# A change to a kernel

A Trainium2 kernel in raw Bass. Each change is traced through the code before it is run; then its result is given, and at the end why.

## The inputs

From the reference program:

~~~python
D_MODEL = 1024
BATCH = 1
SEQ = 512
DEPTH = 1
D_MIX = D_MODEL
D_LRU = D_MIX // 2
LRU_BLOCKS = 8
LRU_BLOCK = D_LRU // LRU_BLOCKS
CONV_WIDTH = 4
LRU_C = 8.0
N_HEADS = 8
N_KV_HEADS = 2
GQA_GROUP = N_HEADS // N_KV_HEADS
HEAD_DIM = (D_MIX - D_LRU) // N_HEADS
D_ATTN = N_HEADS * HEAD_DIM
WINDOW = 128
BLOCK_Q = 128
D_FF = 2816
RMS_EPS = 1e-6
D_IN = 2 * D_LRU + (N_HEADS + 2 * N_KV_HEADS) * HEAD_DIM
MASK_VALUE = -1e30
DEPTH_2 = 2
GRID_W = 64
CTX_LEN = 256
N_MIXERS = 4
D_FF_2 = -(-8 * D_MODEL // (3 * 256)) * 256
DEEPNORM_ALPHA = (2 * DEPTH_2) ** 0.25
DEEPNORM_BETA = (8 * DEPTH_2) ** -0.25
LN_EPS = 1e-5
ROPE_BASE = 10000.0
CHUNK = 64
NEG_INF = -1e30
RET_HEADS = 4
RET_DK = D_MODEL // RET_HEADS
RET_DV = 2 * RET_DK
NA_HEADS = 16
NA_DH = D_MODEL // NA_HEADS
NA_WIN_ROWS = 8
NA_WIN_COLS = 16
NA_QBLOCK_W = 16
NA_BAND_W = NA_QBLOCK_W + NA_WIN_COLS
MLA_HEADS = 16
MLA_NOPE = 64
MLA_ROPE = 32
MLA_V = 64
MLA_Q_LORA = 512
MLA_KV_LORA = 256
MLA_QBLOCK = 128
def setup_inputs(seed=0):
    out = dict(first_inputs(seed))
    for name, value in second_inputs(seed + 1).items():
        if name != "x":
            out[name + "_2"] = value
    return out
def setup_inputs(seed=0):
    import zlib
    import numpy as np
    out = dict(_drawn_inputs(seed))
    spreads = {}
    factors = {'b_rg': 23.322,
     'b_ig': 8.0,
     'ffn2_post_g': 3.373,
     'ada_b_2': 5.858,
     'ln_g_2': 2.856,
     'ln_b_2': 2.764,
     'na_rpb_2': 64.0}
    for name, (base, spread) in spreads.items():
        noise = np.random.default_rng([zlib.crc32(name.encode()), seed]).standard_normal(out[name].shape)
        drawn = base * np.exp(spread * noise) if base else spread * noise
        out[name] = __import__('jax').numpy.asarray(drawn.astype(out[name].dtype))
    for name, factor in factors.items():
        out[name] = (out[name] * factor).astype(out[name].dtype)
    return out
~~~

## The kernel

This version passes the check below. Parts that the changes do not touch are left out, as marked.

~~~python
import itertools
import numpy as np
from contextlib import ExitStack
import concourse.bass as bass
from concourse import mybir
ALU = mybir.AluOpType
ACT = mybir.ActivationFunctionType
F32 = mybir.dt.float32
F32R = mybir.dt.float32r
P = 128
L = 512
LC = 256
# ... lines 13 to 24 left out
SEG1 = ((0, 512),)
SEG2 = ((0, 512), (512, 256))
# ... lines 27 to 42 left out
    POFF[_name] = _n
    _n += _w
NPAR = _n
# ... lines 46 to 53 stand in the diff
VSTART = {0: 0, 128: 1, 256: 2, 384: 3, 64: 4, 192: 5, 320: 6}
class Signal:
    def __init__(self, sem, step):
        self.sem, self.step, self.n, self.when = sem, step, 0, {}
    def of(self, *keys):
        self.n += self.step
        for k in keys:
            self.when[k] = self.n
        return self.sem, self.step
# ... lines 63 to 73 left out
class Lane:
    def __init__(self, engine, board):
        self.engine, self.board, self.passed = engine, board, {}
    def wait_ge(self, name, key):
        if not self.board.real:
            return
        s = self.board[name]
        v = s.when[key]
        if self.passed.get(name, 0) < v:
            self.passed[name] = v
            self.engine.wait_ge(s.sem, v)
# ... lines 85 to 92 left out
def schedule():
    items, weights, release = [], [], {}
    owner, turn, chains = {}, {}, {}
    slots, ra, gate_slot = {}, {"a": 0, "b": 0}, {}
    state = {"hid_free": [], "misc_free": [], "h_free": [], "acc_free": []}
    bank6 = (0, 1, 2, 3, 4, 5)
    def put(kind, **kw):
        items.append(Work(kind=kind, id=len(items), **kw))
        return items[-1]
    def bank(some=bank6):
# ... lines 103 to 105 left out
    def seat(b, signal, key):
        before = owner.get(b, [])
        owner[b] = [(signal, key)]
        return before
    def tmp(which, n):
# ... lines 111 to 113 left out
        keys = [(which, i + k) for k in range(w)]
        return (0 if which == "a" else 1024) + i * 256, [e for k in keys for e in slots.get(k, [])], keys
    def free(keys, *events):
        for k in keys:
            slots[k] = list(events)
    def step(s):
        wait = next(chains[s][1], None)
# ... lines 121 to 138 left out
    def over(j, signal, key):
# ... lines 140 to 185 left out
    def rows(srcs, ver, after, key, dest, order=(4, 5, 0, 1, 2, 3), pairs=False):
# ... lines 187 to 207 left out
    def sum_add(inst, s, c, tile, ready, square, after=()):
        it = put("sum", inst=inst, s=s, c=c, tile=tile, ready=ready, square=square, after=list(after), off=0)
# ... lines 210 to 214 left out
        sum_add(inst, s, j, tile, ready, square, state["acc_free"] if first <= j < first + 2 else ())
# ... lines 216 to 220 left out
    def root(inst, s, eps, b, before):
# ... lines 222 to 224 left out
        off, after, keys = tmp("b", 256)
# ... lines 226 to 242 left out
    def mod_send(c, s, ready, after):
        off, free_before, keys = tmp("a", 256)
# ... lines 245 to 267 left out
        before = seat(b, "ln_t", (inst, 7, s))
# ... lines 269 to 311 left out
        done = itertools.count()
# ... lines 313 to 384 left out
    def first_mixer():
        pro = state["misc_free"]
        put("mix_setup", after=pro)
        put("mix_pad", after=pro)
        def scaled(name, dst, by=None):
# ... lines 390 to 400 left out
        def recurrences():
            th = {}
            for c in range(4):
                off, after, keys = tmp("a" if c < 2 else "b", L)
# ... lines 405 to 446 left out
        def scores(i):
            n, kv = divmod(i, 2)
            b0 = (0, 2)[i % 2]
            before = [owner.get(b0, []), owner.get(b0 + 1, [])]
            owner[b0] = owner[b0 + 1] = [("drain_dve", ("att", i))]
            put("att_scores", i=i, n=n, kv=kv, b0=b0, before=before, after=att[("s", i % 3)])
        def turn_weights(i):
            KT = 1 if i < 2 else 2
            put("att_turn", i=i, KT=KT, before=[seat(4 + kt, "drain_act", ("att", i, kt)) for kt in range(KT)],
                after=att[("p", i % 2)])
            att[("s", i % 3)] = [("att_ps", ("turn", i, KT - 1))]
        def attend(i):
            n, kv = divmod(i, 2)
            put("att_out", i=i, n=n, kv=kv, KT=1 if i < 2 else 2, before=seat(6, "drain_dve", ("att_o", n, kv)), after=pro + lru_over)
            att[("p", i % 2)] = [("att_ps", ("out", i))]
        def norm_queries(n):
            off, after, keys = tmp("a", L)
# ... lines 464 to 466 left out
        def norm_lru():
            offs = []
            for c in range(4):
                off, after, keys = tmp("a", L)
# ... lines 471 to 518 left out
    def retention():
        pro = state["misc_free"]
        put("ret_setup", after=pro)
        ov = {"qk": pro, "v": pro, "oc": pro, "p": [[], []], "st": pro, "g": pro}
# ... lines 523 to 530 left out
        for h in range(4):
# ... lines 532 to 559 left out
            for t0, n, tiles in ((512, 256, (4, 5)), (0, 512, (0, 1, 2, 3, 4, 5))):
                def score(i, t0=t0, n=n, tiles=tiles):
                    kt, b = tiles[i], (4, 5)[i % 2]
# ... lines 563 to 580 left out
                bb = 6 if t0 == 0 else 7
# ... lines 582 to 593 left out
            ov["st"] = [("ret_ps", ("s", h, 0, 5)), ("drain_dve", ("ret_p", h, 0, 5)), ("drain_dve", ("ret_p", h, 0, 4))]
# ... lines 595 to 603 left out
            ov["g"] = [("ret_lo", (h, t, 3)) for t in (512, 0)]
            state["acc_free"] = ov["g"]
# ... lines 606 to 609 left out
            done = columns([(("ret_o", j2, h), (2, 512), 4, ("yr", h), outs(j2)) for j2 in range(4)],
                           SUB2 if h == 3 else SEG2, batch=4 if h == 3 else 1)
            state["hid_free"] = [done]
        state["misc_free"] = ov["g"] + ov["v"] + ov["qk"] + ov["st"] + ov["oc"]
    def columns_qk(k, w, h, post):
        j = block(("ret_qk", w * 8 + h * 2 + k), (SLOT,))
        for t0, n in SEG2:
            force_tokens(t0, n)
            b = bank()
            g = put("mm", w=j, base=0, nk=DC, src=("h", 4), t0=t0, n=n, bank=b, po=0,
                    before=seat(b, "drain_act" if t0 == 512 else "drain_dve", len(items)))
            tick(DC * (n + 32) / 800)
            post(g)
# ... lines 623 to 638 stand in the diff
            def k_post(g, c, half=half):
# ... lines 640 to 682 stand in the diff
                s = g.t0 // 256
                put("na_o", j=j, s=s, g=g.id, bank=g.bank, t0=g.t0, n=g.n, after=ov["q"])
                summed("l10", s, j, "x", [("drain_dve", ("l10", j, s))], False, chain)
            return post
        put("move_x")
        last = columns([(("na_o", j), (SLOT,), DC, ("yn",), [(0, "drain_dve", o_post(j))]) for j in range(DC)], SUB1, batch=4)
        state["hid_free"] = [last]
# ... lines 690 to 711 left out
    ffn("f3", "gu3", "dn3", PARTS2, SEG2, SUB2, SUB3, 5, lambda pi: ("drain_dve", g3), None, only_ada)
# ... lines 713 to 721 left out
    for it in items:
        if it.kind in ("prep", "ada"):
# ... lines 724 to 728 left out
class Tiles:
    def __init__(self, sb, ps):
        self.X, self.H, self.HID = sb("x", [P, 6144], F32), sb("h", [P, 12288], F32R), sb("hid", [P, 8192], F32R)
        self.WHI, self.WLO = sb("whi", [P, NH, SLOT], F32R), sb("wlo", [P, NH, SLOT], F32R)
        self.RAW, self.M = sb("raw", [P, NR, SLOT], F32), sb("misc", [P, 14976], F32)
        self.TMP, self.PAR, self.CON = sb("tmp", [P, 2840], F32), sb("par", [P, NPAR], F32), sb("con", [P, 386], F32)
        self.MOD, self.ST, self.PS = sb("mod", [P, 264], F32), sb("st", [P, 8], F32), ps("ps", [P, 8, 512], F32)
        self.ident, self.one1024, self.one512 = self.CON[:, 0:128], self.CON[:, 128:256], self.CON[:, 256:384]
# ... lines 737 to 747 left out
    def hid(self, half, k, pitch, t0, n):
        o = half * 4096 + k * pitch + t0
        return self.HID[:, o:o + n]
    def at(self, o, n):
        return self.M[:, o:o + n]
# ... lines 753 to 774 left out
    def cond(self, who):
        return self.M[:, COND + who * 1024:COND + (who + 1) * 1024]
    def xl(self, c, o, n):
        return self.M[:, MX + c * 515 + o:MX + c * 515 + o + n]
    def msm(self, o, n):
        return self.M[:, MSM + o:MSM + o + n]
    def att_w(self, i, nk):
        buf = (self.M[:, MS:MS + 1024], self.M[:, MS + 1024:MS + 2048], self.TMP[:, 1024:2048])[i % 3]
        return buf[:, 0:4 * nk].rearrange("p (g k) -> p g k", g=4)
    def att_t(self, i, kt):
        return self.M[:, MP + (i % 2) * 1024 + kt * 512:MP + (i % 2) * 1024 + (kt + 1) * 512]
    def att_o(self, n):
        return self.M[:, MO:MO + 2048].rearrange("p (g t) -> p g t", g=4)[:, :, n * P:(n + 1) * P]
    def qk(self, w, k, t0, n):
# ... lines 789 to 798 stand in the diff
    if t0 == 0 and kt < 4:
        return "ret_ll", 384 - 128 * kt
    if t0 == 0:
        return "ret_gs", 128 - 128 * (kt - 4)
    return "ret_ll", 384 - 128 * (kt - 4)
def lo_of(j):
    return "lo_pool" if j % 2 else "lo_dve"
def sync_program(e, w, S, m, dram, items, loads):
    loaded = [0]
    def ring(upto):
        while loaded[0] < min(upto, len(loads)):
# ... lines 810 to 819 left out
            if it.kind == "ada":
                e.dma_start(m.RAW[:, r % NR, :], dram["ada"][it.layer, it.c]).then_inc(*S[f"d_ring{r % NR}"].of(r))
# ... lines 822 to 825 left out
            e.dma_start(dst, weight_source(dram, it.src)).then_inc(*S[f"d_ring{r % NR}"].of(r))
    for it in items:
        if it.kind == "setup":
            e.dma_start(m.PAR[:, :], dram["params"]).then_inc(*S["d_par"].of("par"))
            e.dma_start(m.CON[:, :], dram["consts"]).then_inc(*S["d_par"].of("all"))
            x_all = m.X[:, :].rearrange("p (c t) -> p c t", c=DC)
            for s in range(2):
                e.dma_start(x_all[:, :, s * 256:(s + 1) * 256],
                            dram["x"].rearrange("c p t -> p c t")[:, :, s * 256:(s + 1) * 256]).then_inc(*S[f"d_xh{s}"].of(0))
                ring(s + 1)
        elif it.kind in ("prep", "ada"):
            ring(it.raw + NR)
        elif it.kind == "cond":
            for ev in it.after:
                w.wait_ge(*ev)
            e.dma_start(m.M[:, COND:COND + 2048], dram["cond"]).then_inc(*S["d_cond"].of(it.turn))
        elif it.kind == "ctx_load":
            e.dma_start(m.x(it.c, 512, 256), dram["ctx"][it.c]).then_inc(*S[f"d_xc{it.c}"].of(0))
        elif it.kind == "mix_setup":
            for ev in it.after:
                w.wait_ge(*ev)
            e.dma_start(m.at(MBD, 1024), dram["gates"]).then_inc(*S["d_misc"].of("gates"))
            e.dma_start(m.at(MMASK, 256), dram["mask1"]).then_inc(*S["d_misc"].of("mask1"))
        elif it.kind == "ret_setup":
            for ev in it.after:
                w.wait_ge(*ev)
            e.dma_start(m.at(RDI, 1152), dram["dist"]).then_inc(*S["d_misc"].of("dist"))
            e.dma_start(m.at(RCS, 1024), dram["rope"]).then_inc(*S["d_misc"].of("rope"))
        elif it.kind == "na_setup":
            for ev in it.after:
                w.wait_ge(*ev)
            e.dma_start(m.at(NMSK, 768), dram["mask2"]).then_inc(*S["d_misc"].of("mask2"))
        elif it.kind == "na_shift":
            for ev in it.after:
                w.wait_ge(*ev)
            for i, s in enumerate((4, 5, 6)):
                w.wait_ge("drain_act", (("na_v", it.half), i))
                w.wait_ge("drain_act", (("na_v", it.half), i + 1))
                e.dma_start(m.M[0:64, NVV + s * 512:NVV + (s + 1) * 512],
# ... lines 865 to 874 stand in the diff
                        m.x(it.c, it.s * 256, 256, True)).then_inc(*S["d_out"].of((it.c, it.s)))
    w.wait_ge("d_out", (DC - 1, 1))
def tensor_program(e, w, S, m, items):
    def products(out, whi, wlo, xhi, xlo, first, last, shared=False):
        e.matmul(out, whi, xlo, start=first, stop=False, skip_group_check=shared)
        e.matmul(out, wlo, xhi, start=False, stop=False, skip_group_check=shared)
        return e.matmul(out, whi, xhi, start=False, stop=last, skip_group_check=shared)
    def wait_all(events):
        for ev in events:
            w.wait_ge(*ev)
# ... lines 885 to 888 left out
        kind = it.src[0]
# ... lines 890 to 909 left out
    def mm(it):
# ... lines 911 to 913 left out
        for k in range(it.nk):
# ... lines 915 to 918 left out
            done = products(out, m.WHI[:, slot, o:o + P], m.WLO[:, slot, o:o + P], xhi, xlo, k == 0, k == it.nk - 1)
        done.then_inc(*S["ps"].of(it.id))
    def step(it):
        k = it.k
        xhi, xlo = moving(it, k)
        for g in it.groups:
# ... lines 925 to 928 left out
            done = products(m.ps(g), m.WHI[:, slot, k * P:(k + 1) * P], m.WLO[:, slot, k * P:(k + 1) * P], xhi, xlo,
# ... lines 930 to 932 left out
    def rows(it):
# ... lines 934 to 936 left out
        for g in it.groups:
# ... lines 938 to 940 left out
            done = products(m.PS[:, g.bank, :], m.h(0, k, g.tt * P, P), m.h(1, k, g.tt * P, P),
# ... lines 942 to 950 left out
        e.matmul(out, m.one1024, m.acc(it.s, 6), start=True, stop=False)
        w.wait_ge("acc", (it.inst, it.s, 7))
        e.matmul(out, m.one1024, m.acc(it.s, 7), start=False, stop=True).then_inc(*S["ps"].of(("mean", it.inst, it.s)))
    def root_sum(it):
        w.wait_ge("acc", (it.inst, it.s, 7))
        wait_all(it.before)
        for i in range(2):
            for c in (6, 7):
                done = e.matmul(m.PS[:, it.bank, i:i + 1], m.acc(it.s, c)[:, i * P:(i + 1) * P], m.one1024[:, 0:1],
                                start=c == 6, stop=c == 7, skip_group_check=True)
        done.then_inc(*S["ps"].of(("root", it.inst, it.s)))
    def root_row(it):
        w.wait_ge("root_dve", ("diag", it.inst, it.s))
        for i in range(2):
            done = e.matmul(m.root_row(it.bank)[:, i * P:(i + 1) * P], m.one1024, m.tmp(it.off + i * P, P), start=True, stop=True,
                            skip_group_check=True)
# ... lines 967 to 973 left out
    def v_turn(it):
        w.wait_ge("drain_dve", (("v",), 0))
        wait_all(it.before)
        for tt in range(4):
            done = e.transpose(m.PS[:, it.bank, tt * P:(tt + 1) * P], m.at(MGA + 1536 + tt * P, P), m.ident)
        done.then_inc(*S["att_ps"].of("v"))
    def att_scores(it):
        nk = P if it.n == 0 else 2 * P
        k0 = it.n * P - (nk - P)
        pp = slice(it.kv * 64, it.kv * 64 + 64)
        w.wait_ge("drain_dve", (("k",), 0))
        for g in range(4):
# ... lines 986 to 988 left out
            done = e.matmul(m.PS[:, it.b0 + g // 2, (g % 2) * 256:(g % 2) * 256 + nk],
# ... lines 990 to 992 left out
    def att_turn(it):
        s = m.att_w(it.i, it.KT * P)
        for kt in range(it.KT):
            wait_all(it.before[kt])
            for g in range(4):
# ... lines 998 to 1001 left out
                done = e.transpose(m.PS[:, 4 + kt, g * P:(g + 1) * P], s[:, g, kt * P:(kt + 1) * P], m.ident)
            done.then_inc(*S["att_ps"].of(("turn", it.i, kt)))
    def att_out(it):
        pp = slice(it.kv * 64, it.kv * 64 + 64)
        w.wait_ge("drain_act", "v_turn")
        wait_all(it.before)
        for kt in range(it.KT):
            tt = it.n - (it.KT - 1) + kt
            w.wait_ge("drain_act", ("att", it.i, kt))
            done = e.matmul(m.PS[pp, 6, :], m.at(MV + tt * P + it.kv * 64, 64), m.att_t(it.i, kt),
                            start=kt == 0, stop=kt == it.KT - 1)
        done.then_inc(*S["att_ps"].of(("out", it.i)))
    def att_norm(it):
# ... lines 1015 to 1017 left out
        for g in range(4):
            done = e.matmul(m.PS[:, 7, 0:P], m.one512, sq[:, g, :], start=g == 0, stop=g == 3)
        done.then_inc(*S["att_ps"].of(("norm", it.n)))
    def lru_sq(it):
        w.wait_ge("lru_act", ("ysq", it.c))
        wait_all(it.before)
        e.matmul(m.PS[:, 7, :], m.one512, m.tmp(it.off, L), start=it.c == 0, stop=it.c == 3).then_inc(*S["lru_ps"].of(it.c))
    def ret_score(it):
        for k in range(2):
# ... lines 1027 to 1036 left out
            done = e.matmul(m.PS[:, it.bank, 0:it.n], m.qk(1, k, it.kt * P, P), m.qk(0, k, it.t0, it.n), start=k == 0, stop=k == 1)
        done.then_inc(*S["ret_ps"].of(("s", it.h, it.t0, it.i)))
    def ret_value(it):
        pw = m.at(RPA + (it.i % 2) * 512, it.n)
        w.wait_ge("drain_dve", ("ret_p", it.h, it.t0, it.i))
        w.wait_ge("drain_act", (("ret_v", it.h), it.kt))
        for c in range(4):
            wait_all(it.before[c])
            done = e.matmul(m.PS[:, c, 0:it.n], m.at(RVV + it.kt * 512 + c * P, P), pw, start=it.i == 0, stop=it.last)
            if it.last or c == 3:
                done.then_inc(*S["ret_ps"].of(("v", it.h, it.t0, it.i, c)))
    def ret_finish(it):
        wait_all(it.before)
        w.wait_ge("ret_dve", ("sa", it.h, it.t0))
        e.matmul(m.PS[:, it.bank, 0:it.n], m.one512, m.tmp(it.offs[0], it.n), start=True, stop=False)
        w.wait_ge("ret_pool", ("sb", it.h, it.t0))
# ... lines 1053 to 1089 stand in the diff
            "na_turn": na_turn, "na_attend": na_attend, "step": step, "mean": mean, "root_sum": root_sum, "root_row": root_row}
    w.wait_ge("d_par", "all")
    for it in items:
        if it.kind in part:
            part[it.kind](it)
def scalar_program(e, w, S, m, items, release):
    moved = [False]
    def wait_all(events):
        for ev in events:
            w.wait_ge(*ev)
    def cond(it):
        w.wait_ge("d_cond", it.turn)
        e.activation(m.M[:, COND:COND + 2048], m.M[:, COND:COND + 2048], ACT.Silu).then_inc(*S["cond"].of(it.turn))
    def prep(it):
# ... lines 1104 to 1108 left out
        e.copy(m.WHI[:, j % NH, 0:n], m.RAW[:, it.raw % NR, 0:n]).then_inc(*S["hi"].of(j))
    def sums(it):
# ... lines 1111 to 1113 left out
        key = (it.inst, it.s, it.c)
        wait_all(it.ready)
        wait_all(it.after)
        if it.c < 2:
            e.activation(m.acc(it.s, it.c), src, ACT.Square).then_inc(*S["acc_act"].of(key))
# ... lines 1119 to 1129 left out
    def mod_send(it):
        who, x = it.s // 2, m.x(it.c, it.s * 256, 256)
        scale, bias = m.mod(0, who, 1, it.c), m.mod(0, who, 0, it.c)
# ... lines 1133 to 1135 left out
        e.activation(m.tmp(it.off, 256), x, ACT.Identity, scale=scale, bias=bias).then_inc(*S["h_full"].of((4, it.c, it.s)))
# ... lines 1137 to 1142 left out
    def ln_send(it):
        t = m.x(it.c, it.s * 256, 256, moved[0])
        scale, bias = m.mod(it.layer, it.who, it.g + 1, it.c), m.behind(it.idx, it.c)
# ... lines 1146 to 1148 left out
        e.activation(m.tmp(it.uoff, 256), t, ACT.Identity, scale=scale, bias=bias).then_inc(*S["h_full"].of((it.ver, it.c, it.s)))
        wait_all(it.after)
        src = t.rearrange("p (r c) -> p r c", c=64) if it.permute else t
        e.activation(m.h_part(0, it.c, it.s, it.permute), src, ACT.Identity, scale=scale, bias=bias).then_inc(
            *S["h_hi"].of((it.ver, it.c, it.s)))
# ... lines 1154 to 1161 left out
        e.activation(x, x, ACT.Identity, bias=m.par("ln_b", 24 + it.c)).then_inc(*S["x_out"].of(("l11", it.c, it.s)))
# ... lines 1163 to 1170 left out
            e.activation(s, m.ps(it), ACT.Silu).then_inc(*S["drain_act"].of(it.g, ("gate", *it.key)))
# ... lines 1172 to 1179 left out
            e.copy(m.f(it.j, it.t0, it.n), m.ps(it)).then_inc(*S["drain_act"].of(it.g, *it.fs))
# ... lines 1181 to 1188 left out
    def lru_gate(it):
        w.wait_ge("lru_ps", ("gate", it.c, it.gi))
        dst, bias = ((m.at(MP + it.c * 512, 512), "b_rg"), (m.at(MS + it.c * 512, 512), "b_ig"))[it.gi]
# ... lines 1192 to 1213 left out
    def att_scores(it):
        s, o = m.att_w(it.i, P if it.n == 0 else 2 * P), 48 + (it.i % 3) * 24
        nm, es, total = m.msm(o + 4, 4), m.msm(o + 8, 4), m.msm(o + 12, 4)
# ... lines 1217 to 1223 left out
        for kt in range(it.KT):
# ... lines 1225 to 1256 left out
        e.copy(m.f(it.j, it.t0, it.n), m.ps(it)).then_inc(*S["drain_act"].of(it.g, ("mix_o", it.j, it.s)))
# ... lines 1258 to 1277 left out
    def ret_copy(it):
        for c in range(4):
            w.wait_ge("ret_ps", ("v", it.h, it.t0, it.last, c))
            wait_all(it.after)
            e.copy(m.ret_o(c, it.t0, it.n), m.PS[:, c, 0:it.n]).then_inc(*S["drain_act"].of(("ret_o", it.h, it.t0, c)))
        for c in range(4):
            w.wait_ge("drain_act", ("ret_o", it.h, it.t0, c))
            wait_all(it.slots[c])
            e.activation(m.tmp(it.offs[c], it.n), m.ret_o(c, it.t0, it.n), ACT.Square).then_inc(*S["ret_act"].of(("sq", it.h, it.t0, c)))
    def ret_finish(it):
# ... lines 1288 to 1290 left out
        e.activation(m.rs(t0, n), m.PS[:, it.bank, 0:n], ACT.Sqrt, bias=m.eps[RMS_EPS]).then_inc(*S["drain_act"].of(("ret_rs", h, t0)))
        for c in range(4):
            w.wait_ge("ret_y", (h, t0, c))
            wait_all(it.over)
            e.copy(m.hid(0, c, 768, t0, n), m.at(RGG + c * 768 + t0, n)).then_inc(*S["ret_act"].of(("hi", h, t0, c)))
    def na_q(it):
        w.wait_ge("ps", it.g)
        wait_all(it.after)
        e.mul(m.at(NQ + it.c * 512, 512), m.PS[:, it.bank, :], 0.125).then_inc(*S["drain_act"].of(it.g, ("na_q", it.half, it.c)))
    def na_k(it):
        w.wait_ge("ps", it.g)
        wait_all(it.after)
# ... lines 1303 to 1321 stand in the diff
            "ln_send": ln_send, "ln_out": ln_out, "store": store, "gate": gate, "up": up, "down_f": down_f, "rows_copy": rows_copy, "mix_lambda": mix_lambda,
            "lru_gate": lru_gate, "rec_a": rec_a, "rec_b": rec_b, "rec_d": rec_d, "rec_f": rec_f, "v_turn": v_turn,
            "att_scores": att_scores, "att_turn": att_turn, "att_norm": att_norm, "lru_sq": lru_sq, "lru_rs": lru_rs,
            "lru_out": lru_out, "mix_o": mix_o, "ret_setup": ret_setup, "ret_decay": ret_decay, "qk_ctx": qk_ctx, "ret_g": ret_g,
            "ret_copy": ret_copy, "ret_finish": ret_finish, "na_q": na_q, "na_k": na_k, "na_scores": na_scores,
            "na_turn": na_turn, "na_attend": na_attend, "move_x": move_x}
    w.wait_ge("d_par", "all")
    for it in items:
        if it.kind in part:
            part[it.kind](it)
def vector_program(e, w, S, m, items, release):
    moved = [False]
    def wait_all(events):
        for ev in events:
            w.wait_ge(*ev)
# ... lines 1337 to 1341 left out
    def prep(it):
        j = it.j
        if j % 2 == 0:
# ... lines 1345 to 1347 left out
            e.tensor_tensor(m.WLO[:, j % NH, 0:n], m.RAW[:, it.raw % NR, 0:n], m.WHI[:, j % NH, 0:n], ALU.subtract).then_inc(*S["lo_dve"].of(j))
    def sums(it):
        if it.c < 2:
            return
        acc, key = m.acc(it.s, it.c), (it.inst, it.s, it.c)
# ... lines 1353 to 1367 left out
    def root_diag(it):
# ... lines 1369 to 1373 left out
        for i in range(2):
            done = e.tensor_scalar(m.tmp(it.off + i * P, P), m.ident, r[:, i:i + 1], scale, ALU.mult, ALU.mult)
# ... lines 1376 to 1453 left out
            e.tensor_tensor(s, m.ps(it), m.rs(it.t0, it.n), ALU.mult).then_inc(*S["drain_dve"].of(it.g))
# ... lines 1455 to 1472 left out
        for key in it.f_before:
            w.wait_ge("drain_act" if it.pi == 1 else "drain_dve", key)
        e.tensor_tensor(f, f, m.ps(it), ALU.add).then_inc(*S["drain_dve"].of(it.g, *it.fs))
# ... lines 1476 to 1517 left out
    def scaled(it):
# ... lines 1519 to 1523 left out
        if it.by is None:
            done = e.tensor_tensor(dst, src, rs, ALU.mult)
        else:
            done = e.scalar_tensor_tensor(out=dst, in0=src, scalar=it.by, in1=rs, op0=ALU.mult, op1=ALU.mult)
# ... lines 1528 to 1555 left out
    def att_scores(it):
        nk, i = (P if it.n == 0 else 2 * P), it.i
        s, o = m.att_w(i, nk), 48 + (i % 3) * 24
        mx, nm, es, total, rec = (m.msm(o + 4 * j, 4) for j in range(5))
# ... lines 1560 to 1576 left out
    def att_out(it):
        pp = slice(it.kv * 64, it.kv * 64 + 64)
# ... lines 1579 to 1622 left out
    def qk_rope(it):
# ... lines 1624 to 1626 left out
        for half in range(2):
# ... lines 1628 to 1631 left out
            e.tensor_tensor(u, m.PS[:, it.b0, :], s1, ALU.mult).then_inc(*S["drain_dve"].of(it.g0))
            w.wait_ge("ps", it.g)
            wait_all(it.slots[half * 2 + 1])
            e.tensor_tensor(v, m.PS[:, it.bank, :], s2, ALU.mult).then_inc(*S["drain_dve"].of(it.g))
            w.wait_ge("drain_dve", it.g)
            wait_all(it.after)
            e.tensor_tensor(m.qk(wq, half, 0, 512), u, v, ALU.subtract if half == 0 else ALU.add).then_inc(*S["qk"].of((h, wq, half)))
# ... lines 1639 to 1646 left out
    def ret_copy(it):
        w.wait_ge("ret_act", ("sq", it.h, it.t0, 1))
        a = m.tmp(it.offs[0], it.n)
        e.tensor_tensor(a, a, m.tmp(it.offs[1], it.n), ALU.add).then_inc(*S["ret_dve"].of(("sa", it.h, it.t0)))
    def ret_finish(it):
        h, t0, n, rs = it.h, it.t0, it.n, m.rs(it.t0, it.n)
        w.wait_ge("drain_act", ("ret_rs", h, t0))
        e.reciprocal(rs, rs).then_inc(*S["ret_dve"].of(("rs", h, t0)))
        w.wait_ge("ret_dve", ("rs", h, t0))
        for c in range(5):
# ... lines 1657 to 1662 left out
            if c > 0:
                k = c - 1
                w.wait_ge("ret_act", ("hi", h, t0, k))
# ... lines 1666 to 1690 stand in the diff
        w.wait_ge("ps", it.g)
        for s in range(2):
            w.wait_ge("x_out", ("l01", it.j, s))
        wait_all(it.after)
        e.scalar_tensor_tensor(out=x.rearrange("p (c r) -> p c r", r=8), in0=m.PS[:, it.bank, 0:it.n].rearrange("p (c r) -> p c r", r=8),
                               scalar=m.mod(1, 0, 2, it.j), in1=old, op0=ALU.mult, op1=ALU.add).then_inc(
            *S["drain_dve"].of(it.g, ("l10", it.j, it.s)))
    def move_x(it):
        moved[0] = True
    part = {"setup": setup, "prep": prep, "sum": sums, "root_diag": root_diag, "rs_copy": rs_copy, "mean": mean, "rms_send": rms_send,
            "mod_send": mod_send, "norm_apply": norm_apply, "norm_add": norm_add, "ln_apply": ln_apply, "ln_send": ln_send, "ada": ada, "ada_add": ada_add, "gate": gate, "up": up,
# ... lines 1702 to 1708 stand in the diff
            part[it.kind](it)
def gpsimd_program(e, w, S, m, items, release):
    moved = [False]
    def wait_all(events):
        for ev in events:
            w.wait_ge(*ev)
    def prep(it):
        j = it.j
        if j % 2 == 1:
# ... lines 1718 to 1720 left out
            e.tensor_tensor(m.WLO[:, j % NH, 0:n], m.RAW[:, it.raw % NR, 0:n], m.WHI[:, j % NH, 0:n], ALU.subtract).then_inc(*S["lo_pool"].of(j))
    def gate(it):
        if it.scaled:
            s = m.at(GATE + it.slot * 512, it.n)
            w.wait_ge("silu", it.key)
            e.tensor_tensor(s, s, m.rs(it.t0, it.n), ALU.mult).then_inc(
                *S["gate_pool"].of(it.key, *((it.f, "rs", h) for h in halves(it.t0, it.n))))
    def rec_a(it):
        u = m.at(MS + it.c * 512, L)
        w.wait_ge("drain_act", ("lru_gate", it.c, 1))
        e.tensor_tensor(u, u, m.at(MO + it.c * 512, L), ALU.mult).then_inc(*S["lru_pool"].of(("u1", it.c)))
    def rec_g(it):
        g = m.at(MGA + it.c * 512, L)
# ... lines 1734 to 1741 left out
    def lru_out(it):
        w.wait_ge("lru_act", ("yhi", it.c))
        wait_all(it.over)
        e.tensor_tensor(m.hid(1, it.c, 512, 0, L), m.at(MGA + it.c * 512, L), m.hid(0, it.c, 512, 0, L), ALU.subtract).then_inc(*S["y_lo_pool"].of(it.c))
    def ret_copy(it):
        w.wait_ge("ret_act", ("sq", it.h, it.t0, 3))
        a = m.tmp(it.offs[2], it.n)
# ... lines 1749 to 1762 stand in the diff
            "att_scores": att_scores, "lru_out": lru_out, "ret_copy": ret_copy, "na_setup": na_setup, "na_bias": na_bias, "move_x": move_x}
    w.wait_ge("d_par", "all")
    for it in items:
        if it.kind in part:
            part[it.kind](it)
def weight_source(dram, name):
    kind, *at = name
    if kind in ("dn1", "dn2", "dn3", "dn4"):
        j, c0, size = at
        if isinstance(j, tuple):
            return dram[kind][j[0]:j[1] + 1, :, c0 * P:(c0 + size) * P].rearrange("a p n -> p a n")
        return dram[kind][j][:, c0 * P:(c0 + size) * P]
    if kind in ("ret_v", "na_v"):
        return dram[kind][at[0], at[1]]
    if kind == "ret_o":
        j2, h = at
        return dram["ret_o"][j2 * 2:j2 * 2 + 2, :, h * 512:(h + 1) * 512].rearrange("a p n -> p a n")
    return dram[kind][at[0]]
def build_program(nc, ins, out):
    with ExitStack() as ctx:
        m = Tiles(lambda name, shape, dt: ctx.enter_context(nc.sbuf_tensor("t_" + name, shape, dt)),
                  lambda name, shape, dt: ctx.enter_context(nc.psum_tensor(name, shape, dt)))
        S = Board(lambda name: ctx.enter_context(nc.semaphore(name)))
        dram = dict(ins)
# ... lines 1787 to 1880 left out
def kernel(**inputs):
# ... lines 1882 to 1885 left out
    ins = {k: nc.dram_tensor("in_" + k, v.shape, F32, kind="ExternalInput").ap() for k, v in arrays.items()}
# ... lines 1887 to 1891 left out
~~~

## The check

Each version is built for the chip and then run in the instruction-level simulator with its race detector on. The run must end, and the outputs must be finite and agree with the reference within bounds. A version can fail by a data race, a semaphore race, a deadlock, NaN or inf, wrong values, a read of memory that it has not written, or a refusal by the build. The simulator fills memory that was never written with NaN and refuses most reads of bytes that still belong to an earlier tile.

## Change 1, to the kernel above

~~~diff
--- before.py
+++ after.py
@@ -46,8 +46,8 @@
 MQ, MK, MV, MS, MP, MO, MX = 0, 2048, 2560, 3072, 5120, 7168, 9216
 MBD, MMASK, MGA, MSM = 11280, 12304, 12560, 14608
 RQK, ROC, RVV, RPA, RST, RDI, RCS, RGG = 0, 3072, 4096, 7168, 8192, 9728, 10880, 11904
-NQ, NK_, NVV, NSA, NPT, NBM, NSM = 0, 2048, 5120, 9728, 10752, 11776, 14900
-NSTRIP, NMSK = NBM + 1536, NBM + 1536 + 384
+NQ, NK_, NVV, NSA, NBM, NZERO, NMSK, NSM = 0, 2048, 5120, 9728, 10752, 12288, 13696, 14900
+NSTRIP = (12544, 12928, 13312, 14464)
 BAND0 = (0, 64, 192, 256)
 BKIND = (0, 1, 1, 2)
 BOFF = (16, 8, 0)
@@ -623,16 +623,22 @@
         over(j, "ps", g.id)
     def neighbourhood():
         pro = state["misc_free"]
-        ov = {"q": pro, "k": pro, "v": pro, "s": [pro, pro, [e for k in range(4) for e in slots[("a", k)]]],
-              "p": [pro, pro], "bm": [], "strip": []}
+        ov = {"q": pro, "k": pro, "v": pro}
         vslot = lambda tt: tt if tt < 4 else tt + 3
+        weights_free, turned_free, bias_free, strip_free = {}, {}, {}, {}
         for half in range(2):
             rows([("na_v", half, blk) for blk in range(4)], 6, ov["v"], ("na_v", half), lambda tt: NVV + vslot(tt) * 512,
                  (0, 1, 2, 3, 4, 5), half == 0)
             if half == 0:
                 late = pro + [("ps", ("root", "l01v", 2))]
                 put("na_setup", after=late)
-                ov["bm"], ov["strip"] = [("bm", "zero")], late
+                for k in range(6):
+                    weights_free[k] = pro if k < 2 else [e for ab in "ab" for i in range(4) for e in slots.get((ab, i), [])]
+                for k in range(4):
+                    turned_free[k] = [("h_hi", (6, 7, 2))]
+                    strip_free[k] = late
+                for k in range(6):
+                    bias_free[k] = late
             put("na_shift", half=half, after=ov["v"])
             def q_post(g, c, half=half):
                 put("na_q", half=half, c=c, g=g.id, bank=g.bank, after=ov["q"])
@@ -640,43 +646,66 @@
                 put("na_k", half=half, c=c, g=g.id, bank=g.bank, t0=g.t0, n=g.n, after=ov["k"])
             def q_and_k(c, half=half):
                 columns([(("na_qk", half * 4 + c), (SLOT,), DC, ("h", 6),
-                          [(0, "drain_act", lambda g: q_post(g, c))])], SEG1, banks=(5, 6, 7))
+                          [(0, "drain_act", lambda g: q_post(g, c))])], SEG1, banks=(6, 7))
                 last_h = columns([(("na_qk", 8 + half * 4 + c), (SLOT,), DC, ("h", 6),
-                                   [(0, "drain_act", lambda g: k_post(g, c))])], SEG2, banks=(5, 6, 7))
+                                   [(0, "drain_act", lambda g: k_post(g, c))])], SEG2, banks=(6, 7))
                 state["h_free"] = [last_h]
-            def scores(i, half=half):
-                hh, b = divmod(i, 4)
-                if b == 0:
-                    put("na_bias", half=half, hh=hh, strip=ov["strip"], bm=ov["bm"])
-                    ov["strip"] = [("bm", (half, hh, 2))]
-                bb = (0, 1)[i % 2]
-                put("na_scores", half=half, i=i, hh=hh, b=b, bank=bb, before=seat(bb, "drain_dve", ("na_s", half, i)), after=ov["s"][i % 3])
-                if b == 3:
-                    ov["bm"] = [("drain_dve", ("na_s", half, i))]
-            def turn_weights(i, half=half):
-                bb = (2, 3)[i % 2]
-                put("na_turn", half=half, i=i, bank=bb, before=seat(bb, "drain_act", ("na_t", half, i)), after=ov["p"][i % 2])
-                ov["s"][i % 3] = [("na_ps", ("t", half, i))]
-            def attend(i, half=half):
-                hh, b = divmod(i, 4)
-                ob = (4, 5)[(hh // 2) % 2]
-                before = seat(ob, "drain_dve", ("na_y", half, hh // 2)) if b == 0 and hh % 2 == 0 else []
-                put("na_attend", half=half, i=i, hh=hh, b=b, bank=ob, before=before, over=state["hid_free"],
+            def strips(c, half=half):
+                at = [c % 2 * 2 + hd for hd in range(2)]
+                put("na_strip", half=half, c=c, at=at, after=[strip_free[k] for k in at])
+                for k in at:
+                    strip_free[k] = [("bm", (half, c, 2, k % 2))]
+            def bias(c, y, half=half):
+                put("na_bias", half=half, c=c, y=y, at=[c % 2 * 2 + hd for hd in range(2)], after=[bias_free[y * 2 + hd] for hd in range(2)])
+            def scores(p, half=half):
+                c, b = divmod(p, 4)
+                at = [p % 3 * 2 + hd for hd in range(2)]
+                put("na_scores", half=half, p=p, c=c, b=b, at=at, after=[weights_free[k] for k in at],
+                    before=[seat(hd, "drain_dve", ("na_s", half, p, hd)) for hd in range(2)])
+                for hd in range(2):
+                    bias_free[BKIND[b] * 2 + hd] = [("drain_dve", ("na_s", half, p, hd))]
+            def weights_of(p, half=half):
+                put("na_probs", half=half, p=p, at=[p % 3 * 2 + hd for hd in range(2)])
+            def turn_weights(p, half=half):
+                at, to = [p % 3 * 2 + hd for hd in range(2)], [p % 2 * 2 + hd for hd in range(2)]
+                put("na_turn", half=half, p=p, at=at, to=to, after=[turned_free[k] for k in to],
+                    before=[seat(2 + hd, "drain_act", ("na_t", half, p, hd)) for hd in range(2)])
+                for hd in range(2):
+                    weights_free[at[hd]] = [("na_ps", ("t", half, p, hd))]
+            def attend(p, half=half):
+                c, b = divmod(p, 4)
+                to = [p % 2 * 2 + hd for hd in range(2)]
+                before = [seat(4 + hd, "drain_dve", ("na_yh", half, c, hd)) if b == 0 else [] for hd in range(2)]
+                put("na_attend", half=half, p=p, c=c, b=b, to=to, before=before, over=state["hid_free"],
                     tiles=(VSTART[BAND0[b]], VSTART[BAND0[b] + 128], 7, 8))
-                ov["p"][i % 2] = [("na_ps", ("o", half, i))]
-            for i in range(32 + 3):
-                if i < 4:
-                    q_and_k(i)
-                if i < 32:
-                    scores(i)
-                if 0 <= i - 2 < 32:
-                    turn_weights(i - 2)
-                if i - 3 >= 0:
-                    attend(i - 3)
-            free([("a", k) for k in range(4)], *ov["s"][2])
-            ov["q"] = ov["k"] = [("na_ps", ("s", half, 31))]
-            ov["v"] = [("na_ps", ("o", half, 31))]
-        state["acc_free"] = ov["bm"] + ov["strip"] + [("d_misc", "mask2")]
+                for k in to:
+                    turned_free[k] = [("na_ps", ("o", half, p))]
+            strips(0)
+            for y in range(3):
+                bias(0, y)
+            for p in range(16 + 3):
+                if p < 4:
+                    q_and_k(p)
+                if p < 16:
+                    c, b = divmod(p, 4)
+                    scores(p)
+                    if c < 3 and b < 2:
+                        (strips, lambda c: bias(c, 0))[b](c + 1)
+                    if c < 3 and b == 3:
+                        bias(c + 1, 1)
+                    if c > 0 and b == 0:
+                        bias(c, 2)
+                if 0 <= p - 1 < 16:
+                    weights_of(p - 1)
+                if 0 <= p - 2 < 16:
+                    turn_weights(p - 2)
+                if p - 3 >= 0:
+                    attend(p - 3)
+            ov["q"] = ov["k"] = [("na_ps", ("s", half, 15, 1))]
+            ov["v"] = [("na_ps", ("o", half, 15))]
+        free([(ab, i) for ab in "ab" for i in range(4)], ("na_ps", ("t", 1, 15, 1)))
+        bm = [("drain_dve", ("na_s", 1, 15, hd)) for hd in range(2)] + [("bm", (1, 3, 2, 1))]
+        state["acc_free"] = bm + [("d_misc", "mask2")]
         chain = lambda s: layer_norm_chain(s, "l10", 2, lambda c, s: [("drain_dve", ("l10", c, s))], after_ln("l10", 7, 2, 1, 3), True)
         def o_post(j):
             def post(g):
@@ -789,10 +818,15 @@
         return self.M[:, RQK + (w * 2 + k) * 768 + t0:RQK + (w * 2 + k) * 768 + t0 + n]
     def ret_o(self, c, t0, n):
         return self.M[:, ROC + c * 256:ROC + (c + 1) * 256] if t0 == 512 else self.M[:, RQK + c * 512:RQK + c * 512 + n]
-    def na_w(self, i):
-        return (self.M[:, NSA:NSA + 512], self.M[:, NSA + 512:NSA + 1024], self.TMP[:, 0:512])[i % 3]
-    def na_t(self, i):
-        return self.M[:, NPT + (i % 2) * 512:NPT + (i % 2) * 512 + 512]
+    def na_w(self, k):
+        return self.M[:, NSA + k * 512:NSA + (k + 1) * 512] if k < 2 else self.TMP[:, (k - 2) * 512:(k - 1) * 512]
+    def na_t(self, k):
+        return self.X[:, k * 1536:(k + 1) * 1536].rearrange("p (a t) -> p a t", a=2)[:, :, 512:768]
+    def na_b(self, y, hd):
+        o = NBM + (y * 2 + hd) * 256
+        return self.M[:, o:o + 2 * (NZERO - o)].rearrange("p (a t) -> p a t", a=2)[:, :, 0:256]
+    def na_small(self, k, i):
+        return self.M[:, NSM + k * 4 + i:NSM + k * 4 + i + 1]
 def halves(t0, n):
     return range(t0 // 256, -(-(t0 + n) // 256))
 def decay_event(t0, kt):
@@ -865,10 +899,12 @@
                             m.M[64:128, NVV + i * 512:NVV + (i + 1) * 512]).then_inc(*S["d_vs"].of((it.half, i, 0)))
                 e.dma_start(m.M[64:128, NVV + s * 512:NVV + (s + 1) * 512],
                             m.M[0:64, NVV + (i + 1) * 512:NVV + (i + 2) * 512]).then_inc(*S["d_vs"].of((it.half, i, 1)))
-        elif it.kind == "na_bias":
-            for ev in it.strip:
-                w.wait_ge(*ev)
-            e.dma_start(m.at(NSTRIP, 384), dram["rpb"][it.half * 8 + it.hh]).then_inc(*S["d_strip"].of((it.half, it.hh)))
+        elif it.kind == "na_strip":
+            for hd in range(2):
+                for ev in it.after[hd]:
+                    w.wait_ge(*ev)
+                e.dma_start(m.at(NSTRIP[it.at[hd]], 384), dram["rpb"][it.half * 8 + it.c * 2 + hd]).then_inc(
+                    *S[f"d_strip{it.at[hd]}"].of((it.half, it.c)))
         elif it.kind == "store":
             w.wait_ge("x_out", ("l11", it.c, it.s))
             e.dma_start(dram["out"][it.c][:, it.s * 256:(it.s + 1) * 256],
@@ -1053,37 +1089,43 @@
         e.matmul(m.PS[:, it.bank, 0:it.n], m.one512, m.tmp(it.offs[2], it.n), start=False, stop=True).then_inc(
             *S["ret_ps"].of(("ms", it.h, it.t0)))
     def na_scores(it):
-        c, pp = it.hh // 2, slice((it.hh % 2) * 64, (it.hh % 2) * 64 + 64)
-        q = m.M[pp, NQ + c * 512 + it.b * P:NQ + c * 512 + (it.b + 1) * P]
-        k = NK_ + c * 768
-        w.wait_ge("drain_act", ("na_q", it.half, c))
-        w.wait_ge("drain_act", ("na_k", it.half, c, 0))
-        wait_all(it.before)
-        e.matmul(m.PS[:, it.bank, 0:256], q, m.M[pp, k + BAND0[it.b]:k + BAND0[it.b] + 256], start=True, stop=True, skip_group_check=True)
-        w.wait_ge("drain_act", ("na_k", it.half, c, 512))
-        e.matmul(m.PS[:, it.bank, 256:512], q, m.M[pp, k + 512:k + 768], start=True, stop=True, skip_group_check=True).then_inc(
-            *S["na_ps"].of(("s", it.half, it.i)))
+        q, k = NQ + it.c * 512 + it.b * P, NK_ + it.c * 768
+        w.wait_ge("drain_act", ("na_q", it.half, it.c))
+        w.wait_ge("drain_act", ("na_k", it.half, it.c, 0))
+        w.wait_ge("drain_act", ("na_k", it.half, it.c, 512))
+        for hd in range(2):
+            wait_all(it.before[hd])
+        for o, keys in ((0, k + BAND0[it.b]), (256, k + 512)):
+            for hd in range(2):
+                pp = slice(hd * 64, hd * 64 + 64)
+                done = e.matmul(m.PS[:, hd, o:o + 256], m.M[pp, q:q + P], m.M[pp, keys:keys + 256], start=True, stop=True,
+                                skip_group_check=True)
+                if o:
+                    done.then_inc(*S["na_ps"].of(("s", it.half, it.p, hd)))
     def na_turn(it):
-        s = m.na_w(it.i)
-        w.wait_ge("na_w", (it.half, it.i))
-        wait_all(it.before)
-        for kt in range(4):
-            done = e.transpose(m.PS[:, it.bank, kt * P:(kt + 1) * P], s[:, kt * P:(kt + 1) * P], m.ident)
-        done.then_inc(*S["na_ps"].of(("t", it.half, it.i)))
+        for hd in range(2):
+            s = m.na_w(it.at[hd])
+            w.wait_ge("na_w", (it.half, it.p, hd))
+            wait_all(it.before[hd])
+            for kt in range(4):
+                done = e.transpose(m.PS[:, 2 + hd, kt * P:(kt + 1) * P], s[:, kt * P:(kt + 1) * P], m.ident)
+            done.then_inc(*S["na_ps"].of(("t", it.half, it.p, hd)))
     def na_attend(it):
-        r0 = (it.hh % 2) * 64
-        w.wait_ge("drain_act", ("na_t", it.half, it.i))
-        wait_all(it.before)
+        for hd in range(2):
+            w.wait_ge("drain_act", ("na_t", it.half, it.p, hd))
+            wait_all(it.before[hd])
         for kt in range(4):
             t = it.tiles[kt]
             if 4 <= t < 7:
                 w.wait_ge("d_vs", (it.half, 2, 1))
             else:
                 w.wait_ge("drain_act", (("na_v", it.half), t if t < 4 else t - 3))
-            v = NVV + t * 512 + it.hh * 64
-            done = e.matmul(m.PS[r0:r0 + 64, it.bank, it.b * P:(it.b + 1) * P], m.at(v, 64), m.na_t(it.i)[:, kt * P:(kt + 1) * P],
-                            start=kt == 0, stop=kt == 3, skip_group_check=True)
-        done.then_inc(*S["na_ps"].of(("o", it.half, it.i)))
+            for hd in range(2):
+                v = NVV + t * 512 + (it.c * 2 + hd) * 64
+                done = e.matmul(m.PS[hd * 64:hd * 64 + 64, 4 + hd, it.b * P:(it.b + 1) * P], m.at(v, 64),
+                                m.na_t(it.to[hd])[:, kt // 2, kt % 2 * P:(kt % 2 + 1) * P], start=kt == 0, stop=kt == 3,
+                                skip_group_check=True)
+        done.then_inc(*S["na_ps"].of(("o", it.half, it.p)))
     part = {"mm": mm, "rows": rows, "lru_gate": lru_gate, "v_turn": v_turn,
             "att_scores": att_scores, "att_turn": att_turn, "att_out": att_out, "att_norm": att_norm, "lru_sq": lru_sq,
             "ret_score": ret_score, "ret_value": ret_value, "ret_finish": ret_finish, "na_scores": na_scores,
@@ -1303,19 +1345,24 @@
         e.copy(m.at(NK_ + it.c * 768 + it.t0, it.n), m.PS[:, it.bank, 0:it.n]).then_inc(
             *S["drain_act"].of(it.g, ("na_k", it.half, it.c, it.t0)))
     def na_scores(it):
-        s, o = m.na_w(it.i), NSM + (it.i % 3) * 8
-        w.wait_ge("na_dve", ("nm", it.half, it.i))
-        e.activation(s, s, ACT.Exp, bias=m.at(o + 1, 1), accum_out=m.at(o + 2, 1)).then_inc(*S["na_act"].of(("p", it.half, it.i)))
+        for hd in range(2):
+            s, k = m.na_w(it.at[hd]), it.at[hd]
+            w.wait_ge("na_dve", ("nm", it.half, it.p, hd))
+            e.activation(s, s, ACT.Exp, bias=m.na_small(k, 1), accum_out=m.na_small(k, 2)).then_inc(*S["na_act"].of(("p", it.half, it.p, hd)))
     def na_turn(it):
-        w.wait_ge("na_ps", ("t", it.half, it.i))
-        wait_all(it.after)
-        e.copy(m.na_t(it.i), m.PS[:, it.bank, :]).then_inc(*S["drain_act"].of(("na_t", it.half, it.i)))
+        for hd in range(2):
+            w.wait_ge("na_ps", ("t", it.half, it.p, hd))
+            wait_all(it.after[hd])
+            e.copy(m.na_t(it.to[hd]), m.PS[:, 2 + hd, :].rearrange("p (a t) -> p a t", a=2)).then_inc(
+                *S["drain_act"].of(("na_t", it.half, it.p, hd)))
     def na_attend(it):
-        if it.b == 3 and it.hh % 2 == 1:
-            k = it.half * 4 + it.hh // 2
-            w.wait_ge("na_ps", ("o", it.half, it.i))
+        if it.b == 3:
+            k = it.half * 4 + it.c
+            w.wait_ge("na_ps", ("o", it.half, it.p))
             wait_all(it.over)
-            e.copy(m.hid(0, k, 512, 0, L), m.PS[:, it.bank, :]).then_inc(*S["na_act"].of(("y", k)))
+            for hd in range(2):
+                pp = slice(hd * 64, hd * 64 + 64)
+                e.copy(m.hid(0, k, 512, 0, L)[pp, :], m.PS[pp, 4 + hd, :]).then_inc(*S["na_act"].of(("y", k, hd)))
     def move_x(it):
         moved[0] = True
     part = {"cond": cond, "prep": prep, "sum": sums, "root_sum": root_sum, "rms_send": rms_send, "mod_send": mod_send, "alpha": alpha,
@@ -1666,25 +1713,31 @@
                 e.tensor_tensor(m.hid(1, k, 768, t0, n), m.at(RGG + k * 768 + t0, n), m.hid(0, k, 768, t0, n), ALU.subtract).then_inc(
                     *S["ret_lo"].of((h, t0, k)))
     def na_scores(it):
-        s, o, key = m.na_w(it.i), NSM + (it.i % 3) * 8, (it.half, it.i)
-        mx, nm, su, rc = (m.at(o + j, 1) for j in range(4))
-        w.wait_ge("na_ps", ("s", *key))
-        w.wait_ge("bm", (it.half, it.hh, 2))
-        wait_all(it.after)
-        e.tensor_tensor_reduce(s, m.PS[:, it.bank, :], m.at(NBM + BKIND[it.b] * 512, 512), 1.0, -3.0e38, ALU.add, ALU.max, mx).then_inc(
-            *S["drain_dve"].of(("na_s", *key)))
-        w.wait_ge("drain_dve", ("na_s", *key))
-        e.tensor_scalar(nm, mx, -1.0, None, ALU.mult).then_inc(*S["na_dve"].of(("nm", *key)))
-        w.wait_ge("na_act", ("p", *key))
-        e.reciprocal(rc, su).then_inc(*S["na_dve"].of(("rc", *key)))
-        w.wait_ge("na_dve", ("rc", *key))
-        e.tensor_scalar(s, s, rc, None, ALU.mult).then_inc(*S["na_w"].of(key))
+        for hd in range(2):
+            k, key = it.at[hd], (it.half, it.p, hd)
+            w.wait_ge("na_ps", ("s", *key))
+            w.wait_ge("bm", (it.half, it.c, BKIND[it.b], hd))
+            wait_all(it.after[hd])
+            e.tensor_tensor_reduce(m.na_w(k).rearrange("p (a t) -> p a t", a=2), m.PS[:, hd, :].rearrange("p (a t) -> p a t", a=2),
+                                   m.na_b(BKIND[it.b], hd), 1.0, -3.0e38, ALU.add, ALU.max, m.na_small(k, 0)).then_inc(
+                *S["drain_dve"].of(("na_s", *key)))
+            w.wait_ge("drain_dve", ("na_s", *key))
+            e.tensor_scalar(m.na_small(k, 1), m.na_small(k, 0), -1.0, None, ALU.mult).then_inc(*S["na_dve"].of(("nm", *key)))
+    def na_probs(it):
+        for hd in range(2):
+            s, k, key = m.na_w(it.at[hd]), it.at[hd], (it.half, it.p, hd)
+            w.wait_ge("na_act", ("p", *key))
+            e.reciprocal(m.na_small(k, 3), m.na_small(k, 2)).then_inc(*S["na_dve"].of(("rc", *key)))
+            w.wait_ge("na_dve", ("rc", *key))
+            e.tensor_scalar(s, s, m.na_small(k, 3), None, ALU.mult).then_inc(*S["na_w"].of(key))
     def na_attend(it):
-        if it.b == 3 and it.hh % 2 == 1:
-            k = it.half * 4 + it.hh // 2
-            w.wait_ge("na_act", ("y", k))
-            e.tensor_tensor(m.hid(1, k, 512, 0, L), m.PS[:, it.bank, :], m.hid(0, k, 512, 0, L), ALU.subtract).then_inc(
-                *S["drain_dve"].of(("na_y", it.half, it.hh // 2)))
+        if it.b == 3:
+            k = it.half * 4 + it.c
+            for hd in range(2):
+                pp = slice(hd * 64, hd * 64 + 64)
+                w.wait_ge("na_act", ("y", k, hd))
+                e.tensor_tensor(m.hid(1, k, 512, 0, L)[pp, :], m.PS[pp, 4 + hd, :], m.hid(0, k, 512, 0, L)[pp, :], ALU.subtract).then_inc(
+                    *S["drain_dve"].of(("na_yh", it.half, it.c, hd), *([("na_y", it.half, it.c)] if hd else [])))
     def na_o(it):
         x = m.x(it.j, it.t0, it.n, True)
         old = m.X[:, it.j * 768:it.j * 768 + 512].rearrange("p (r c) -> p c r", c=64)[:, 32 * it.s:32 * it.s + 32, :]
@@ -1702,7 +1755,7 @@
             "down_f": down_f, "gated": gated, "mix_lambda": mix_lambda, "mix_pad": mix_pad, "scaled": scaled, "conv": conv, "rec_a": rec_a, "rec_c": rec_c,
             "rec_e": rec_e, "att_scores": att_scores, "att_out": att_out, "att_norm": att_norm, "lru_rs": lru_rs, "lru_out": lru_out,
             "ret_setup": ret_setup, "ret_decay": ret_decay, "qk_rope": qk_rope, "ret_score": ret_score, "ret_copy": ret_copy,
-            "ret_finish": ret_finish, "na_scores": na_scores, "na_attend": na_attend, "na_o": na_o, "move_x": move_x}
+            "ret_finish": ret_finish, "na_scores": na_scores, "na_probs": na_probs, "na_attend": na_attend, "na_o": na_o, "move_x": move_x}
     w.wait_ge("d_par", "all")
     for it in items:
         if it.kind in part:
@@ -1749,14 +1802,14 @@
         e.tensor_tensor(a, a, m.tmp(it.offs[3], it.n), ALU.add).then_inc(*S["ret_pool"].of(("sb", it.h, it.t0)))
     def na_setup(it):
         wait_all(it.after)
-        e.memset(m.at(NBM, 1536), 0.0).then_inc(*S["bm"].of("zero"))
+        e.memset(m.at(NZERO, 256), 0.0).then_inc(*S["bm"].of("zero"))
     def na_bias(it):
-        w.wait_ge("d_strip", (it.half, it.hh))
         w.wait_ge("d_misc", "mask2")
-        wait_all(it.bm)
-        for y in range(3):
-            e.tensor_tensor(m.at(NBM + y * 512, 256), m.at(NSTRIP + BOFF[y] * 8, 256), m.at(NMSK + y * 256, 256), ALU.add).then_inc(
-                *S["bm"].of((it.half, it.hh, y)))
+        for hd in range(2):
+            w.wait_ge(f"d_strip{it.at[hd]}", (it.half, it.c))
+            wait_all(it.after[hd])
+            e.tensor_tensor(m.at(NBM + (it.y * 2 + hd) * 256, 256), m.at(NSTRIP[it.at[hd]] + BOFF[it.y] * 8, 256), m.at(NMSK + it.y * 256, 256),
+                            ALU.add).then_inc(*S["bm"].of((it.half, it.c, it.y, hd)))
     def move_x(it):
         moved[0] = True
     part = {"prep": prep, "gate": gate, "rec_a": rec_a, "rec_g": rec_g,
~~~

### Trace

1. The diff, in order.
 - Constants: NBM moves to 10752, NZERO appears at 12288, NPT goes, NSTRIP becomes four offsets, NMSK is 13696.
 - `neighbourhood`: head pairs, 16 trips per half plus 3; banks 0/1 scores, 2/3 transposes, 4/5 outputs, 6/7 projections; per-slot free lists.
 - `Tiles`: six weight slots (NSA, TMP 0:2048), four turned slots in X, strided bias, six NSM groups.
 - Sync: `na_strip`, four semaphores `d_strip0..3`.
 - Tensor: both heads interleaved in scores and attend.
 - Scalar: loops over hd; y copied by partition halves.
 - Vector: `na_scores` split, `na_probs` new.
 - GpSimd: a 256-wide zero block, bias per y and hd.

2. Layout. Bias blocks fill 10752 + 6·256 = 12288, which is NZERO, ending at 12544. Strips are 12544–12928, 12928–13312, 13312–13696 and 14464–14848. The mask is 13696–14464, where the old `NBM + 1920` put it. NSM is 14900 + 6·4 = 14924, below 14976. Nothing overlaps. The strip read is at most offset 128 + 256 = 384, the strip's length.

3. `na_b`: the slice is `o:o + 2 * (NZERO - o)`, split in two rows. For y=0, hd=0, o=10752, the row is 1536, so the pieces are 10752–11008 and 12288–12544; the slice ends at 13824. For y=2, hd=1, o=12032, the row is 256, the second piece again 12288. The step stays in the partition, as dim 0 is untouched. Is the zero block ordered before its reader? The memset increments `bm` first, all other `bm` increments come from the same GpSimd program, and a wait for count n needs all n increments. That covers the zero block.

4. Bias reuse. p=0: biases (0,0),(0,1),(0,2) precede. After p=1, `bias(1, 0)` waits for na_s of p=0, the last user of y=0. After p=3, `bias(1, 1)` waits for na_s of p=2. After p=4, `bias(1, 2)` waits for na_s of p=3. Users come at p=4, 5 and 7, each with `w.wait_ge("bm", (it.half, it.c, BKIND[it.b], hd))`. In half 1 the lists carry over from p=12, 14 and 15. No overwrite.

5. Strip reuse. `strips(1)` at p=0 takes slots 2,3; `strips(2)` at p=4 takes 0,1 after `("bm", (half, 0, 2, hd))`; `strips(3)` at p=8 takes 2,3 after bm (half,1,2), issued at p=4. Half 1's `strips(0)` waits for bm (0,2,2). Each semaphore has one DMA in flight, because the next issues only after a bias that waited for the previous one. The Trainium skill's DMA page warns against two in-flight DMAs sharing a semaphore; four names avoid that. The Board body is left out, but `d_ring{r % NR}` is named dynamically too.

6. Weight slots. p=0,1,2 take pairs (0,1),(2,3),(4,5); p=3 returns to (0,1). `turn_weights(0)` is put at trip 2, so `weights_free` holds ("t",0,hd) before `scores(3)`. At the end p=13 uses 2,3, p=14 uses 4,5 and p=15 uses 0,1. The final `free` names t(15,1), the last transpose; all na_ps increments come from TensorE, whose matmuls finish in program order by the Trainium skill's TensorE page. TMP is therefore released correctly.

7. Does the first TMP write meet an earlier tile? `weights_free` for k≥2 gathers `slots` of a and b 0..3, i.e. TMP 0:2048, after `rows` of half 0 over all token tiles. If a norm step still ran later with a b slot, this would be too early. `rows` must have version 6 of every tile beforehand; its body is left out. The printed list covers both halves, including events pushed during `rows`. NSM groups 2–5 lack `pro` in their own list, but Vector at p=0 has already waited for `pro`, earlier in its stream.

8. Turned slots: `X[:, k*1536:(k+1)*1536]` in two rows of 768, columns 512:768. These are the context tokens of chunks 2k and 2k+1; k=3 ends at 6144. Are they dead? `turned_free` is ("h_hi",(6,7,2)); `ln_send` in Scalar reads `t` for h_full and h_hi, and this is the last context chunk if chunks run upward. `na_o` reads only columns j*768 to +512, and waits for x_out only with s 0 and 1. The new x waits on `ov["q"]`, consistent with a place over Q/K. A context use after h_hi would stand in lines left out; none shows.

9. Turned reuse: `turn_weights(2)` at trip 4 takes slots 0,1, freed by ("o",half,0) put at trip 3. Half 1 inherits o(0,14) and o(0,15). The read `[:, kt // 2, kt % 2 * P...]` gives key blocks 0..3 in order, and `tiles` is unchanged. Values agree.

10. PSUM. Banks 0/1: the next p waits for na_s of that hd. Scores use partitions 0–63 and 64–127 as different row tiles, which the PSUM page forbids in one bank at once; here hd selects bank 0 or 1. Attend writes bank 4 partitions 0–63 and bank 5 partitions 64–127. `start` at kt=0 clears bits over the bank, but column groups b are sequential per bank, so finished sums keep their data. At b=0 `seat` returns na_yh of the previous c. Scalar reads bank 4+hd, and Vector reads it after ("y",k,hd), so never together. Projections were moved off bank 5.

11. Vector operands: one PSUM input (bank hd) and one SBUF input in `tensor_tensor_reduce`, all [128,2,256], accumulator [128,1]. Output half: PSUM partitions 64–127 with HID of the same partitions. `na_small(k,3)` is written by the reciprocal before the multiply, with a wait on rc; `na_small(k,2)` comes from Exp, waited for through na_act. Scalar's Exp waits for nm, which follows both the reduction and the old slot's release.

12. Deadlock. Trip p on Vector: na_s(p), then probs(p-1), which needs Exp(p-1), earlier on Scalar. TensorE: s(p), t(p-2), o(p-3); t(p-2) needs probs(p-2), put in trip p-1. Scalar: Exp(p), copy t(p-2), which needs o(p-4), put in trip p-1. Every edge points backward in item order. Lines placing prep items are left out.

13. Keys: ("na_y", half, c) is kept as an alias on hd=1, the later increment, with c equal to the old hh//2, so it covers both heads. `na_probs` is in the Vector dispatch; `na_strip` is handled in the sync chain. `ov["v"]` and `ov["q"]` name o(15) and s(15,1), the last ones. acc_free waits for both last reductions and the last bias; mask, strip and zero reads precede these.

14. Weighing: no printed line gives a fault. The riskiest new access is the Scalar copy into X's context columns, closed by `turned_free[k] = [("h_hi", (6, 7, 2))]`; the next is TMP 1024:2048, closed by the gathered slot events. What remains uncertain is context and TMP use in lines left out. The forecast is a pass.

Verdict before the run: it passes the check (chance of passing: 80 in 100).

### Result

The version passed the check. It also gave the right result on a Trainium2 chip.

## Why change 1 passed

A near version failed with a semaphore race:

~~~text
SemaphoreRace: Pool (I-28196) waits for semaphore $117 d_strip >= 16, which can be met by SP (I-1227) (incremented it to 16) and also by SP (I-1228) (incremented it to 32): on hardware the wait may pass after either.
~~~

From that version to this one:

~~~diff
--- before.py
+++ after.py
@@ -905,5 +905,5 @@
                     w.wait_ge(*ev)
                 e.dma_start(m.at(NSTRIP[it.at[hd]], 384), dram["rpb"][it.half * 8 + it.c * 2 + hd]).then_inc(
-                    *S["d_strip"].of((it.half, it.c, hd)))
+                    *S[f"d_strip{it.at[hd]}"].of((it.half, it.c)))
         elif it.kind == "store":
             w.wait_ge("x_out", ("l11", it.c, it.s))
@@ -1807,5 +1807,5 @@
         w.wait_ge("d_misc", "mask2")
         for hd in range(2):
-            w.wait_ge("d_strip", (it.half, it.c, hd))
+            w.wait_ge(f"d_strip{it.at[hd]}", (it.half, it.c))
             wait_all(it.after[hd])
             e.tensor_tensor(m.at(NBM + (it.y * 2 + hd) * 256, 256), m.at(NSTRIP[it.at[hd]] + BOFF[it.y] * 8, 256), m.at(NMSK + it.y * 256, 256),
~~~

The place most easily broken is the strip load. `na_strip` issues two DMAs back to back, one per head, with no wait on the first before the second. In the near version both did `*S["d_strip"].of((it.half, it.c, hd))`, so Pool's wait for head 0 was `d_strip >= 16`. The message names SP I-1227 (to 16) and I-1228 (to 32) as able to meet it.

The rule comes from the message, and the Trainium skill's DMA page gives the mechanism: a DMA's 16 is made of separate engine completions, so two DMAs in flight on one semaphore can fill each other's count. Pool could then add a strip that had not fully landed.

Here `S[f"d_strip{it.at[hd]}"]` gives each of the four strip slots its own semaphore. A slot's next DMA waits for `("bm", (half, c, 2, k % 2))`, a bias sum that had itself waited for that slot's previous load, so one DMA per semaphore is in flight.

The kernel before the change used a single `d_strip` safely: it loaded one head at a time, and `ov["strip"] = [("bm", (half, hh, 2))]` held the next load behind Pool's reading of the last. Issuing loads in pairs removed that protection.

The trace in hindsight. Step 5 decided it: it named two in-flight DMAs on one semaphore and closed it with four names and the `bm` wait, which the near version's message confirms.

Step 10 is false for c = 0: "At b=0 `seat` returns na_yh of the previous c" holds for c = 1 to 3. At c = 0 no previous c exists in that half, and `rows` has just been put over banks (0, 1, 2, 3, 4, 5); its seating lies in left-out lines.

Steps 7 and 8 rested on left-out lines: the extent of `rows`, the chunk order behind ("h_hi", (6, 7, 2)), and the place of the new x. Step 5 left the Board body open, and step 12 the placing of prep items. The pass, in the simulator and on the chip, settles these for this version.

To carry over. When a change issues DMAs in pairs that were issued one at a time, check for each wait on a DMA semaphore that every DMA on it which the wait does not count is ordered after the wait, or after the completion of the DMAs that the wait counts. A semaphore for each DMA in flight, whose next DMA waits for an instruction that itself waited for the previous one, is one way to get this.
